# A change to a kernel

A Trainium2 kernel in raw Bass. Each change is traced through the code before it is run; then its result is given, and at the end why.

## The inputs

From the reference program:

~~~python
D_MODEL = 2048
BATCH = 1
SEQ = 256
DEPTH = 1
D_MIX = D_MODEL
D_POOL = D_MIX // 4
D_HYENA = 3 * D_MIX // 8
D_GMLP = D_MIX - D_POOL - D_HYENA
POOL_WINDOWS = (2, 4, 8, 16)
N_POOL_GROUPS = len(POOL_WINDOWS)
POOL_GROUP_DIM = D_POOL // N_POOL_GROUPS
HYENA_GROUP_DIM = 128
N_HYENA_GROUPS = D_HYENA // HYENA_GROUP_DIM
FILTER_BANDS = 16
FILTER_EMB = 1 + 2 * FILTER_BANDS
FILTER_HIDDEN = 64
DECAY_TARGET = 1e-2
FAST_DECAY_PCT = 0.3
SLOW_DECAY_PCT = 1.5
CHUNK = 128
GMLP_HEAD_DIM = 128
N_GMLP_HEADS = D_GMLP // GMLP_HEAD_DIM
D_IN_PROJ = D_POOL + 3 * D_HYENA + 2 * D_GMLP
D_FF = 5632
CONV_WIDTH = 3
RMS_EPS = 1e-6
LN_EPS = 1e-5
CHUNK_2 = 64
N_MEM = 256
NORM_EPS = 1e-6
NEG_INF = -1e30
A_HEADS = 8
A_HEAD_DIM = 128
A_WIDTH = A_HEADS * A_HEAD_DIM
A_LEFT_CHUNKS = 8
A_BAND = (A_LEFT_CHUNKS + 1) * CHUNK_2
REL_CLIP = 128
B_HEADS = 16
B_HEAD_DIM = 64
B_WIDTH = B_HEADS * B_HEAD_DIM
DECAY_LORA = 64
ICLR_LORA = 64
GN_EPS = 64e-5
C_HEADS = 4
C_HEAD_DIM = 256
def setup_inputs(seed=0):
    out = dict(first_inputs(seed))
    for name, value in second_inputs(seed + 1).items():
        if name != "x":
            out[name + "_2"] = value
    return out
def setup_inputs(seed=0):
    import zlib
    import numpy as np
    out = dict(_drawn_inputs(seed))
    spreads = {}
    factors = {'pool_b': 5.084,
     'hy_short_b': 6.621,
     'hy_filt_freq1': 8.0,
     'hy_filt_freq2': 8.0,
     'gm_ln_g': 2.891,
     'gm_ln_b': 7.042,
     'ffn_conv_b': 4.235,
     'a_q_g_2': 8.0,
     'a_k_g_2': 8.0,
     'b_mu_w_2': 64.0,
     'b_k_k_2': 64.0,
     'b_k_a_2': 12.271,
     'b_ln_b_2': 22.113,
     'mem_norm_g_2': 8.0,
     'c_q_g_2': 8.0,
     'c_k_g_2': 8.0,
     'a_rel_bias_2': 8.0,
     'b_w2_2': 5.691,
     'b_ln_w_2': 4.678}
    for name, (base, spread) in spreads.items():
        noise = np.random.default_rng([zlib.crc32(name.encode()), seed]).standard_normal(out[name].shape)
        drawn = base * np.exp(spread * noise) if base else spread * noise
        out[name] = jnp.asarray(drawn.astype(out[name].dtype))
    for name, factor in factors.items():
        out[name] = (out[name] * factor).astype(out[name].dtype)
    return out
~~~

## The kernel

This version passes the check below. Parts that the changes do not touch are left out, as marked.

~~~python
from contextlib import ExitStack, contextmanager
from itertools import count
import numpy as np
import concourse.bass as bass
from concourse import mybir
ALU = mybir.AluOpType
ACT = mybir.ActivationFunctionType
F32 = mybir.dt.float32
F32R = mybir.dt.float32r
AX_X = mybir.AxisListType.X
P = 128
T = 256
# ... lines 13 to 15 left out
D_HY = HY * P
FF_TILES = 5632 // P
FF_HALF = FF_TILES // 2
CHUNK = 64
NCH = T // CHUNK
# ... lines 21 to 29 left out
RING = 4
# ... lines 31 to 51 left out
NPAR = _at
# ... lines 53 to 62 left out
def const_tables():
# ... lines 64 to 66 left out
    eye = (r == c)
# ... lines 68 to 76 left out
def hyena_tables():
# ... lines 78 to 87 left out
    tt = np.linspace(0.0, 1.0, T, dtype=f32)[:, None]
# ... lines 89 to 94 left out
    decay = np.exp(-(tt * np.abs(deltas)[None, :]).astype(np.float64)).astype(f32)
    decay = decay.reshape(P, 2, D_HY)
# ... lines 97 to 122 left out
        before = {k: base.get(k, 0) + extra.get(k, 0) for k in keys}
# ... lines 124 to 132 left out
def build(nc, a):
    out_ap = a["out"]
    with ExitStack() as ctx:
# ... lines 136 to 139 left out
        banks = [ctx.enter_context(nc.psum_tensor(f"bank{i}", [P, 512], F32)) for i in range(8)]
# ... lines 141 to 144 left out
        par = sb("par", [P, NPAR])
# ... lines 146 to 154 left out
        def place(name, shape, at, dt=F32):
# ... lines 156 to 175 left out
        decay = place("decay", [P, 2, D_HY], 70 * K)
# ... lines 177 to 224 left out
        bd = {}
        at = 40 * K
# ... lines 227 to 233 left out
        decay_c = [place(f"m_decay{j}", [P, NCH, 1], 71 * K + 32 * j) for j in range(2)]
# ... lines 235 to 237 left out
        at = 80 * K
# ... lines 239 to 256 left out
        S = place("S", [P, 2, CHUNK], at)
        SA = place("SA", [P, 2, CHUNK], 19 * K)
        S_dec = place("S_dec", [P, CHUNK], at + 1024)
# ... lines 260 to 290 left out
        psum_for_dve = sem("psum_for_dve")
        psum_for_act = sem("psum_for_act")
# ... lines 293 to 338 left out
        def con_(name):
            s, n = CC[name]
            return con[:, s:s + n]
# ... lines 342 to 345 left out
        HALVES = (slice(0, 64), slice(64, P))
        STATE = (2, 6)
        OUT = (6, 2)
        def b64(bank):
            return banks[bank][:, 0:NCH * CHUNK].rearrange("p (c t) -> p c t", c=NCH)
        def upper64(bank):
            return banks[bank][:, T:T + NCH * CHUNK].rearrange("p (c t) -> p c t", c=NCH)
        def out_of(h):
            return banks[OUT[h]][HALVES[h], T:2 * T]
        def bcast(ap2d, n):
            return ap2d.unsqueeze(1).broadcast_to([P, n, ap2d.shape[1]])
# ... lines 357 to 359 left out
        def _(pool):
# ... lines 361 to 374 left out
            for c in range(4):
                cs = slice(4 * c, 4 * c + 4)
                pool.dma_start(memx[:, cs, :], a["memT"][:, cs, :]).then_inc(mem_in[c], 16)
# ... lines 378 to 383 left out
        def _(pe):
            n = Counts(pe)
            slots = count()
            def mm(out, lhsT, rhs, start=True, stop=True):
                return pe.matmul(out, lhsT, rhs, start=start, stop=stop, skip_group_check=True)
# ... lines 389 to 415 left out
            def from_dve(k=1):
                pe.wait_ge(dve_for_pe, n.next("dve", k))
            def from_act(k=1):
                pe.wait_ge(act_for_pe, n.next("act", k))
            def norm_sums(*accs, k=2):
# ... lines 421 to 424 left out
                m.then_inc(psum_for_act, 1)
# ... lines 426 to 430 left out
            mm(banks[3][0:64, 0:T], fw1[:, :], feat[:, :]).then_inc(psum_for_dve, 1)
# ... lines 432 to 434 left out
            mm(banks[3][0:64, 0:T], fw2[:, :], fh[3][:, :]).then_inc(psum_for_dve, 1)
# ... lines 436 to 438 left out
            def filter_products(c, *qs):
                for q in qs:
                    mm(banks[LAST_FILTER[c][q]][:, 0:384], by_parity(fh[3][:, :])[:, c, :],
                       fw3[:, q * 384:(q + 1) * 384]).then_inc(psum_for_dve, 1)
# ... lines 443 to 450 left out
            for tab, src in ((0, f_sum), (1, f_bwd)):
                for odd in range(2):
                    for c in range(2):
                        if tab and odd:
                            pe.wait_ge(even_kept, c + 1)
                        mm(banks[FILTER_BANKS[tab][odd][c]][:, 0:384], dft[:, tab, odd, 0:P],
                           src[:, odd, c * 384:(c + 1) * 384]).then_inc(psum_for_dve if odd else psum_for_act, 1)
# ... lines 458 to 461 left out
            for c in range(2):
                for half in range(2):
# ... lines 464 to 467 left out
                    m.then_inc(psum_for_act, 1)
# ... lines 469 to 471 left out
            for i, (f, c) in enumerate(((0, 0), (0, 1), (1, 0), (1, 1))):
# ... lines 473 to 479 left out
                m.then_inc(psum_for_dve, 1)
            group(0, h_hi, h_lo)
            from_dve(3)
            for j in range(HY):
# ... lines 484 to 487 left out
                if j % 2:
                    m.then_inc(psum_for_dve, 1)
            from_act()
            for j in range(HY):
                m = mm(banks[6][:, 0:T], con_("ones"), gv[:, j, :], j == 0, j == HY - 1)
            m.then_inc(psum_for_dve, 1)
            group(1, h_hi, h_lo)
            from_act()
            for j in range(HY):
                m = mm(banks[7][:, 0:T], con_("ones"), gsq[:, j, :], j == 0, j == HY - 1)
            m.then_inc(psum_for_act, 1)
            group(0, h_hi, h_lo)
            from_dve()
            for e in range(HY):
                for c in range(2):
                    i = 2 * c + e % 2
                    m = pe.transpose(banks[3 + e // 2][:, i * P:(i + 1) * P], gv[:, e, c * P:(c + 1) * P],
                                     con_("ident"))
                if e % 2:
                    m.then_inc(psum_for_act, 1)
# ... lines 508 to 510 left out
            for e in range(HY):
# ... lines 512 to 514 left out
                if e % 2:
                    m.then_inc(psum_for_dve, 1)
# ... lines 517 to 519 left out
            m.then_inc(psum_for_dve, 1)
# ... lines 521 to 525 left out
            tiles_in = [n.next("dve") for _ in range(8)]
            in_order = (dve_for_pe, tiles_in[1::2])
            def mean_square():
                pe.wait_ge(dve_for_pe, tiles_in[7])
                for t in range(2):
                    m = mm(banks[2][:, 0:T], con_("ones"), acc_x[:, t, :], t == 0, t == 1)
                m.then_inc(psum_for_act, 1)
            for half in range(2):
# ... lines 534 to 538 left out
                for q in range(4):
# ... lines 540 to 544 left out
                    for u in range(11):
# ... lines 546 to 551 left out
                        for kk in range(2):
                            for t in range(4):
                                o = p2(pair[t // 2])[:, t % 2, :]
                                wh, wl = wh4[:, kk, t * P:(t + 1) * P], wl4[:, kk, t * P:(t + 1) * P]
                                rh, rl = m_hi[:, 2 * u + kk, :], m_lo[:, 2 * u + kk, :]
                                mm(o, wh, rh, u == 0 and kk == 0 and t % 2 == 0, False)
                                mm(o, wh, rl, False, False)
                                m = mm(o, wl, rh, False, u == 10 and kk == 1 and t % 2 == 1)
# ... lines 560 to 562 left out
            ident = con_("ident")
            def channel_sums(src, bank=7):
                for s in range(2):
                    m = mm(banks[bank][:, 0:T], con_("ones"), src[:, s, :], s == 0, s == 1)
                m.then_inc(psum_for_act, 1)
# ... lines 568 to 570 left out
            def lora_products(*heads_):
                for j in heads_:
# ... lines 573 to 575 left out
                    mm(banks[5 + j % 2][:, 0:T], lora[64:128, j * P:(j + 1) * P], lt[64:128, :])\
                        .then_inc(psum_for_act, 1)
# ... lines 578 to 582 left out
            def values_turned(g):
# ... lines 584 to 590 left out
                m.then_inc(psum_for_act, 1)
# ... lines 592 to 596 left out
            group(MEM_BANKS[3], mh_hi, mh_lo, after={1: key_sums})
            group(MEM_BANKS[4], mh_hi, mh_lo, after={0: lora_and_keys, 1: lambda: lora_products(0, 1),
                                                     2: lambda: lora_products(2, 3), 3: lambda: lora_products(4, 5)})
            group(MEM_BANKS[5], mh_hi, mh_lo, after={0: lambda: lora_products(6, 7), 1: lambda: values_turned(0)})
# ... lines 601 to 621 stand in the diff
                if half != 1:
                    if k % 4 == 0:
                        pe.wait_ge(bank_read[bank], n.now(("fill", bank)))
                        n.next(("fill", bank))
# ... lines 626 to 629 left out
                for kk in {None: range(4), 0: range(2), 1: range(2, 4)}[half]:
                    for t in range(2):
                        wh = w_hi[slot][:, kk, t * P:(t + 1) * P]
                        wl = w_lo[slot][:, kk, t * P:(t + 1) * P]
                        rh, rl = hi[:, (k % 4) * UK + kk, :], lo[:, (k % 4) * UK + kk, :]
                        mm(o[:, t, :], wh, rh, k % 4 == 0 and kk == 0 and t == 0, False)
                        mm(o[:, t, :], wh, rl, False, False)
                        m = mm(o[:, t, :], wl, rh, False, k % 4 == 3 and kk == 3 and t == 1)
# ... lines 638 to 650 left out
                    two_halves(ones_r).then_inc(qk_sums, 1)
            def chain_of(w):
                def sa_of(c):
                    return SA[:, c % 2, :] if c else w["SA0"][:, 0, :]
# ... lines 655 to 677 stand in the diff
                        hs = HALVES[h]
# ... lines 679 to 684 stand in the diff
                state, output, solve = chain_of(chains[1 - g % 2])
                m = {name: of(t) for name, t in bd.items()}
                a_ = lambda hs, c: small["a"][hs, c * CHUNK:(c + 1) * CHUNK]
                v_ = lambda hs, c: small["v"][hs, c * CHUNK:(c + 1) * CHUNK]
                units(0)
                from_dve()
# ... lines 691 to 701 stand in the diff
                t.then_inc(psum_for_act, 1)
                units(1)
                if chain:
# ... lines 705 to 722 stand in the diff
                    from_dve()
# ... lines 724 to 732 stand in the diff
                units(3)
                if chain:
                    from_dve()
# ... lines 736 to 746 stand in the diff
                if chain:
                    from_dve()
# ... lines 749 to 767 stand in the diff
                from_dve()
                for i, o in enumerate((0, P, 2 * P)):
                    t = pe.transpose(banks[7][:, i * P:(i + 1) * P], prb[:, o:o + P], ident)
                t.then_inc(psum_for_act, 1)
                units(6)
                if chain:
                    from_dve()
# ... lines 775 to 781 stand in the diff
                mm(banks[5][:, 0:P], av_t[:, 0, :], prt[:, 0:P])
                mm(banks[5][:, P:T], av_t[:, 0, :], prt[:, P:T], True, False)
                mm(banks[5][:, P:T], av_t[:, 1, :], prt[:, T:T + P], False, True).then_inc(psum_for_dve, 1)
# ... lines 785 to 791 stand in the diff
                    units(8)
                    if chain:
                        squares_sum()
                    from_act(2)
# ... lines 796 to 800 left out
            def squares_sum():
                from_dve()
                mm(banks[5][:, 0:T], head_r[:, :], g_hi[:, :], True, False)
                mm(banks[5][:, 0:T], head_r[:, :], g_lo[:, :], False, True).then_inc(psum_for_act, 1)
            def last_chain(units):
# ... lines 806 to 829 left out
                output(3).then_inc(psum_for_act, 1)
# ... lines 831 to 848 left out
            def scores(h):
# ... lines 850 to 854 left out
                m.then_inc(psum_for_dve, 1)
            def weights_turned(h):
# ... lines 857 to 863 left out
                m.then_inc(psum_for_act, 1)
            def attended(h):
# ... lines 866 to 870 left out
                m.then_inc(psum_for_dve, 1)
# ... lines 872 to 911 left out
        def _(sp):
            sp.dma_start(par[:, 0:KT], a["par"][:, 0:KT]).then_inc(gain_in, 16)
            for s in range(RING):
# ... lines 915 to 918 left out
                cs = slice(4 * s + 2 * (s == 0), 4 * s + 4)
                sp.dma_start(x[:, cs, :], a["xT"][:, cs, :]).then_inc(x_in[s], 16)
            sp.dma_start(con[:, :], a["con"]).then_inc(tab_in, 16)
            sp.dma_start(par[:, KT:NPAR], a["par"][:, KT:NPAR]).then_inc(tab_in, 16)
            at = RING
            for first, units in ((RING, FIRST_BLOCK - RING), (MEM_AT, 12), (FIRST_BLOCK, U_LORA), (MEM_AT + 12, 20),
                                 (FIRST_BLOCK + U_LORA, U_RA + U_C), (MEM_AT + U_MEM, U_MERGE + U_OUT)):
                with sp.Fori(0, units // RING) as i:
                    for s in range(RING):
                        sp.wait_ge(split_done, i * RING + (at + s - RING + 1))
# ... lines 929 to 937 left out
        def _(act):
# ... lines 939 to 942 left out
            def copy(out, in_, scale=1.0):
                return act.activation(out, in_, ACT.Copy, scale=scale)
            def split():
# ... lines 946 to 950 left out
                copy(w_hi[slot][:, :, :], raw[slot][:, :, :]).then_inc(hi_done, 1)
# ... lines 952 to 956 left out
            def psum(k=1):
                act.wait_ge(psum_for_act, n.next("psum", k))
            def from_dve(k=1):
                act.wait_ge(dve_for_act, n.next("dve", k))
            def to_pe(ins):
                ins.then_inc(act_for_pe, 1)
            def to_dve(ins):
                ins.then_inc(act_for_dve, 1)
            def squares(src, sq, arrived):
                for c in range(4):
                    act.wait_ge(arrived[c], 16)
                    cs = slice(4 * c, 4 * c + 4)
# ... lines 969 to 972 left out
            def high_halves(f, hi, with_units=False, quarters=range(4)):
                for c in quarters:
                    if with_units:
                        split()
                    cs = slice(4 * c, 4 * c + 4)
# ... lines 978 to 989 left out
            for quarters in ((0,), (1, 2), (3,), ()):
                split()
                for c in quarters:
                    cs = slice(4 * c, 4 * c + 4)
# ... lines 994 to 999 left out
            copy(head_r[:, :], con_("head_ones")).then_inc(ones_rounded, 1)
# ... lines 1001 to 1113 left out
            def memory_high(q, u):
                if q == 1 and u < 4:
                    cs = slice(4 * u, 4 * u + 4)
# ... lines 1117 to 1145 left out
            def keys_kept(g):
                b = mem_bank(g)
                to_pe(act.activation(msq[:, :, :], b, ACT.Square))
                copy(mk[:, 2 * g:2 * g + 2, :], b).then_inc(bank_read[MEM_BANKS[g]], 1)
# ... lines 1150 to 1153 left out
            def values_kept(g):
                copy(cpair[:, :, :], mem_bank(4 + g)).then_inc(bank_read[MEM_BANKS[4 + g]], 1)
            def values_turned(g):
                psum()
                to_pe(copy(mvt[:, :, g * 2 * P:(g + 1) * 2 * P], banks[2][:, :].rearrange("p (c t) -> p c t", c=2)))
# ... lines 1159 to 1166 left out
            to_dve(act.activation(root3[:, :], root3[:, :], ACT.Sqrt, bias=con_("eps12"), scale=1.0 / D))
# ... lines 1168 to 1186 left out
            copy(lx[:, 1:257], p2(1)[:, 0, :]).then_inc(bank_read[1], 1)
# ... lines 1188 to 1195 left out
            act.activation(spare[:, 0:1], con_("eps6"), ACT.Sigmoid)
# ... lines 1197 to 1209 left out
            to_dve(copy(spare[:, 1:2], yall[:, 0, 0:1]))
# ... lines 1211 to 1222 left out
            def flat(t):
                return t[:, :, :].rearrange("p c t -> p (c t)")
            def keep(dst, src):
                psum()
                to_pe(copy(flat(dst), src[:, 0:NCH * CHUNK]))
            ep4 = small["ep"][:, :].rearrange("p (c t) -> p c t", c=NCH)
            def heads(k, g, par):
# ... lines 1230 to 1233 left out
                if k == 3:
                    copy(small["pr"][:, 1:257], p2(0)[:, 0, :])
                    copy(small["pk"][:, 1:257], p2(0)[:, 1, :]).then_inc(bank_read[0], 1)
                if k == 7:
                    act.wait_ge(keys_ready, n.next("keys"))
                    to_dve(copy(s_hi[:, :, :], sqrk[:, :, :]))
                    copy(small["pv"][:, 1:257], p2(1)[:, 0, :])
# ... lines 1241 to 1244 left out
                if k == 11:
# ... lines 1246 to 1248 left out
                    copy(qk[:, :, :], p2(0)).then_inc(bank_read[0], 1)
                if k == 13:
                    act.wait_ge(qk_sums, n.now("qk"))
                    to_dve(act.activation(flat(qr), banks[7][:, :], ACT.Sqrt, bias=con_("eps6"), scale=1.0 / P))
                    cg_ = yall[:, 8 + g, :]
                    cg4 = cg_.rearrange("p (c t) -> p c t", c=NCH)
                    rate = float(np.exp(-0.5))
                    act.activation(decay_c[par][:, :, :], cg4[:, :, CHUNK - 1:CHUNK], ACT.Exp, scale=-rate)
                    act.activation(ep4[:, :, 1:65], cg4, ACT.Exp, scale=-rate)
                    to_dve(act.activation(small["en"][:, :], cg_, ACT.Exp, scale=rate))
                if k == 15:
                    to_pe(copy(avf[:, :], p2(1)[:, 0, :]))
                    to_dve(act.activation(az[:, :], p2(1)[:, 1, :], ACT.Tanh, scale=0.5))
            def queries(k):
                split()
                if k % 4 == 3:
# ... lines 1265 to 1267 left out
                    copy(cqs[:, 2 * h:2 * h + 2, :], p2(b)).then_inc(bank_read[b], 1)
            def late(units, par, chain=True, tail=False):
                w = chains[par]
                psum()
                copy(flat(w["Vt"]), banks[7][:, T:2 * T])
                to_pe(copy(flat(av_t), banks[7][:, 0:T]))
# ... lines 1274 to 1281 stand in the diff
                from_dve()
                act.activation(prb[:, 0:P], prb[:, 0:P], ACT.Exp, bias=stat[:, 2:3], accum_out=stat[:, 4:5])
                to_dve(act.activation(prb[:, P:3 * P], prb[:, P:3 * P], ACT.Exp, bias=stat[:, 3:4],
# ... lines 1285 to 1291 stand in the diff
                keep(bd["Nt"], banks[4])
                units(4)
                keep(bd["b3"], banks[4])
                psum()
                to_pe(copy(prt[:, :], banks[7][:, 0:3 * P]))
# ... lines 1297 to 1303 stand in the diff
                units(7)
                if tail:
                    output_root()
                    for k in range(8, 11):
# ... lines 1308 to 1321 left out
            def squared_outputs():
                psum()
                for h in range(2):
                    act.activation(small["gsq"][HALVES[h], :], out_of(h), ACT.Square)
                for h in range(2):
                    act.activation(g_hi[HALVES[h], :], out_of(h), ACT.Square)
                copy(small["o"][HALVES[0], :], out_of(0))
                to_dve(copy(small["o"][HALVES[1], :], out_of(1)))
            def output_root():
                psum()
                to_dve(act.activation(small["groot"][:, :], banks[5][:, 0:T], ACT.Sqrt, bias=con_("eps_gn"),
# ... lines 1333 to 1347 left out
            def query_roots(h):
                psum()
                act.activation(croots[:, h, :], banks[7][:, 0:T], ACT.Sqrt, bias=con_("eps6"), scale=1.0 / (2 * P))\
# ... lines 1351 to 1361 left out
            def weights_kept(h):
                psum()
                to_pe(copy(flat(cpt[h]), banks[4][:, :]))
            def y_high(c):
                to_dve(copy(ya_hi[:, 4 * c:4 * c + 4, :], yall[:, 4 * c:4 * c + 4, :]))
# ... lines 1367 to 1373 left out
            act.activation(spare[:, 0:1], con_("eps6"), ACT.Exp)
# ... lines 1375 to 1382 left out
            act.activation(spare[:, 0:1], con_("eps6"), ACT.Exp)
# ... lines 1384 to 1404 left out
            with n.loop(4, land(36) | {"unit": 36, "dve": 2, ("fill", 0): 6, ("fill", 1): 6}) as i:
                for j in range(2):
# ... lines 1407 to 1415 left out
                    to_dve(copy(mg_hi[:, bass.ds(i * 4 + 2 * j, 2), :], macc[:, :, :], 0.5))
# ... lines 1417 to 1419 left out
        def _(dve):
# ... lines 1421 to 1432 left out
            def psum(k=1):
                dve.wait_ge(psum_for_dve, n.next("psum", k))
            def from_act(k=1):
                dve.wait_ge(act_for_dve, n.next("act", k))
            def step(ins):
                ins.then_inc(dve_step, 1)
                n.next("step")
            def settle():
                dve.wait_ge(dve_step, n.now("step"))
            def to_pe(ins):
                ins.then_inc(dve_for_pe, 1)
                n.next("to_pe")
# ... lines 1445 to 1455 left out
            def tt(out, x_, y_, op):
                return dve.tensor_tensor(out, x_, y_, op)
            def stt(out, x_, s, y_, op0, op1):
                return dve.scalar_tensor_tensor(out, x_, s, y_, op0, op1)
            def ts(out, x_, s0, s1=None, op0=ALU.mult, op1=None):
                return dve.tensor_scalar(out, x_, s0, s1, op0) if op1 is None else \
                    dve.tensor_scalar(out, x_, s0, s1, op0, op1)
# ... lines 1463 to 1473 left out
            def normalised(src, gain, f, hi, lo, rt, with_units=False, quarters=range(4)):
# ... lines 1475 to 1479 left out
                for c in quarters:
# ... lines 1481 to 1484 left out
                    cs = slice(4 * c, 4 * c + 4)
# ... lines 1486 to 1542 left out
            def hyena(p):
# ... lines 1544 to 1550 left out
                last = taps([dst[:, j + s, :] for s in range(2)], b, [col("hy_w", 2 * p + s) for s in range(2)],
# ... lines 1552 to 1592 left out
            for tab, dst in enumerate((k_re, k_im)):
                for c in range(2):
                    dve.wait_ge(even_kept, 2 * tab + c + 1)
                    psum()
                    cs = slice(c * 384, (c + 1) * 384)
# ... lines 1598 to 1608 left out
            for i, (f, c) in enumerate(((0, 0), (0, 1), (1, 0), (1, 1))):
                psum()
                zr, zi = (banks[3 + 2 * (i % 2) + k][:, 0:384] for k in range(2))
                cs = slice(c * 384, (c + 1) * 384)
# ... lines 1613 to 1780 left out
            def memory_low(q, u):
# ... lines 1782 to 1785 left out
                for c in range(4):
# ... lines 1787 to 1792 left out
                    if (q, u) == MEM_LOW[c]:
                        cs = slice(4 * c, 4 * c + 4)
# ... lines 1795 to 1842 left out
            step(ts(root3[:, :], banks[2][:, 0:T], 1e-6))
# ... lines 1844 to 1860 left out
            to_act(stt(lt[:, :], lt[:, :], col("mu_wa"), lx[:, 1:T + 1], ALU.mult, ALU.add))
# ... lines 1862 to 1864 left out
            ep4 = small["ep"][:, :].rearrange("p (c t) -> p c t", c=NCH)
            def residual_normed(ts_):
                for t in ts_:
                    step(stt(x[:, t, :], x[:, t, :], col("norm_final", t), root2[:, :], ALU.mult, ALU.mult))
            a4, b4_ = (t.rearrange("p g (c t) -> p (g c) t", t=CHUNK)
                        for t in (yall[:, 8:16, :], ping[:, :, :]))
            def prefix(k):
                src, dst = ((a4, b4_), (b4_, a4))[k % 2]
                s = 1 << k
                step(tt(dst[:, :, s:CHUNK], src[:, :, s:CHUNK], src[:, :, 0:CHUNK - s], ALU.add))
                step(dve.tensor_copy(dst[:, :, 0:s], src[:, :, 0:s]))
                settle()
            def c4(t):
                return t.rearrange("p (c t) -> p c t", c=NCH)
            def flat(t):
                return t[:, :, :].rearrange("p c t -> p (c t)")
            sm = small
            shift = lambda t: (sm[t][:, 0:T], sm[t][:, 1:T + 1])
            ident4 = bcast(con_("ident64"), NCH)
            def rw_of(g):
                return lambda c: col("rwkv", g * RW_COLS + c)
            def keys_of(g):
# ... lines 1887 to 1894 left out
                step(stt(sm["r"][:, :], sm["t0"][:, :], rw(MU_R), now, ALU.mult, ALU.add))
                step(stt(sm["k0"][:, :], sm["k2"][:, :], rw(MU_K), nowk, ALU.mult, ALU.add))
                settle()
                step(ts(sm["kk"][:, :], sm["k0"][:, :], rw(K_K)))
                step(ts(sm["t0"][:, :], icl_g, 1.0, rw(K_A), ALU.subtract, ALU.mult))
                settle()
                step(tt(sm["sq"], sm["kk"][:, :], sm["kk"][:, :], ALU.mult))
                step(stt(sm["k2"][:, :], sm["t0"][:, :], 1.0, sm["k0"][:, :], ALU.add, ALU.mult))
                settle()
                stt(sm["rk"], sm["r"][:, :], rw(R_K), sm["k2"][:, :], ALU.mult, ALU.mult)\
                    .then_inc(keys_ready, 1)
                n.next("keys")
            def heads(k, g, par):
                w = chains[par]
# ... lines 1909 to 1912 left out
                if k == 8:
# ... lines 1914 to 1918 left out
                    read(stt(sm["k0"][:, :], sm["k0"][:, :], 1.0, p2(1)[:, 1, :], ALU.add, ALU.mult), 1)
                    settle()
                    step(stt(sm["v"][:, :], sm["t0"][:, :], rw_of(g)(MU_V), now, ALU.mult, ALU.add))
                if k == 10:
                    dve.wait_ge(head_sums, n.next("sums"))
                    to_act(ts(sm["sq"], banks[7][:, 0:T], 1e-24, None, ALU.max))
                    settle()
                    tt(sm["rk"], banks[7][:, T:2 * T], sm["v"][:, :], ALU.mult).then_inc(sums_read, 1)
                if k == 11:
# ... lines 1928 to 1930 left out
                    step(tt(sm["kk"][:, :], sm["kk"][:, :], sm["sq"], ALU.mult))
# ... lines 1932 to 1934 left out
                    step(tt(sm["t0"][:, :], sm["kk"][:, :], icl_g, ALU.mult))
                if k == 13:
# ... lines 1937 to 1939 left out
                    step(dve.tensor_copy(flat(w["bon"]), sm["rk"]))
                    step(dve.tensor_copy(flat(w["bz"]), sm["k0"][:, :]))
                    from_act(2)
                    step(stt(c4(sm["a"][:, :]), c4(sm["kk"][:, :]), -1.0, ep4[:, :, 0:CHUNK], ALU.mult, ALU.mult))
                    step(tt(bd["b"][:, :, :], c4(sm["t0"][:, :]), c4(sm["en"][:, :]), ALU.mult))
                    step(tt(bd["k"][:, :, :], c4(sm["k2"][:, :]), c4(sm["en"][:, :]), ALU.mult))
                    to_pe(tt(w["r"][:, :, :], c4(sm["r"][:, :]), ep4[:, :, 1:CHUNK + 1], ALU.mult))
# ... lines 1947 to 1951 left out
                return yall[:, bass.ds(i, 1), :].rearrange("p o t -> p (o t)")
            def chain_of(par):
                w, decay = chains[par], decay_c[par]
                def first_state():
# ... lines 1956 to 1966 stand in the diff
                        sent(tt(SA[hs, c % 2, :], banks[STATE[h]][hs, 0:CHUNK], w["SA0"][hs, c, :], ALU.add))
                def state(c):
                    psum()
                    settle()
                    for h, sent in ((0, step), (1, to_pe)):
                        hs = HALVES[h]
                        sent(stt(S[hs, (c + 1) % 2, :], banks[STATE[h]][hs, 0:CHUNK], decay[hs, c, :], S_dec[hs, :],
# ... lines 1974 to 1978 left out
            def normed_output(g, par):
                w = chains[par]
# ... lines 1981 to 1984 left out
                step(ts(sm["gk"][:, :], sm["gk"][:, :], rw_of(g)(LN_W), rw_of(g)(LN_B), ALU.mult, ALU.add))
                settle()
                step(tt(sm["gk"][:, :], sm["gk"][:, :], flat(w["bon"]), ALU.add))
                settle()
                step(stt(y_tile(g + 8), sm["gk"][:, :], 0.5, flat(w["bz"]), ALU.mult, ALU.mult))
            def prepares(g):
                return lambda k: heads(k, g, g % 2)
            def late(units, g, par, chain=True, prepare=None):
                w = chains[par]
                first_state, solved, state = chain_of(1 - par)
                from_act()
                read(stt(az[:, :], az[:, :], 1.0, p2(1)[:, 1, :], ALU.add, ALU.mult), 1)
# ... lines 1997 to 1999 left out
                step(tt(bd["Nt"][:, :, :], b64(3), bcast(con_("upper_in"), NCH), ALU.mult))
                step(tt(bd["Kt"][:, :, :], b64(5), bcast(con_("upper"), NCH), ALU.mult))
                psum()
                step(tt(bd["N"][:, :, :], b64(4), bcast(con_("lower_in"), NCH), ALU.mult))
                to_pe(tt(bd["No"][:, :, :], b64(4), bcast(con_("lower_out"), NCH), ALU.mult))
                settle()
                to_pe(tt(bd["Q"][:, :, :], bd["Nt"][:, :, :], ident4, ALU.add))
                step(dve.reciprocal(flat(qr), flat(qr)))
                settle()
                step(stt(qk[:, 0, :], qk[:, 0, :], col("aq_g"), qr[:, 0, :], ALU.mult, ALU.mult))
# ... lines 2010 to 2015 stand in the diff
                units(0)
                units(1)
                if chain:
                    state(1)
                settle_pe()
# ... lines 2021 to 2026 stand in the diff
                dve.wait_ge(bias_used, n.now("bias") + 1)
                step(dve.memset(prb[0:64, 64:P], NEG))
                to_pe(dve.memset(prb[0:64, P + 192:3 * P], NEG))
# ... lines 2030 to 2034 left out
                to_act(ts(stat[:, 2:4], stat[:, 0:2], -1.0))
                if chain:
                    solved(2)
# ... lines 2038 to 2050 stand in the diff
                step(ts(prb[:, 0:P], prb[:, 0:P], stat[:, 6:7]))
                to_pe(ts(prb[:, P:3 * P], prb[:, P:3 * P], stat[:, 7:8]))
                units(4)
                if chain:
# ... lines 2055 to 2057 left out
                to_pe(tt(bd["F"][:, :, :], bd["F"][:, :, :], b64(3), ALU.add))
# ... lines 2059 to 2061 left out
                to_pe(tt(bd["F"][:, :, :], bd["F"][:, :, :], b64(3), ALU.add))
                psum()
                dve.wait_ge(bank_read[1], n.now(("fill", 1)))
                step(stt(y_tile(g), banks[5][:, 0:T], 0.5, az[:, :], ALU.mult, ALU.mult))
# ... lines 2066 to 2071 left out
                if prepare:
                    for k in range(8, 13):
                        units(k)
                    if chain:
                        normed_output(g - 1, 1 - par)
# ... lines 2077 to 2079 left out
                first_state, solved, state = chain_of(par)
# ... lines 2081 to 2089 left out
                normed_output(g - 1, 1 - par)
# ... lines 2091 to 2097 left out
                normed_output(g, par)
# ... lines 2099 to 2147 left out
            def query_scaled(h):
# ... lines 2149 to 2151 left out
                for s in range(2):
                    q = cqs[:, 2 * h + s, :]
                    m = stt(q, q, col("cq_g", s), croots[:, h, :], ALU.mult, ALU.mult)
                    (step(m) if s == 0 else m.then_inc(query_normed, 1))
            def largest():
# ... lines 2157 to 2160 left out
                to_act(ts(cstat[:, 2:4], cstat[:, 0:2], -1.0 / 16))
            def softmax():
# ... lines 2163 to 2165 left out
                step(ts(cp[:, 0, :], cp[:, 0, :], cstat[:, 6:7]))
                to_pe(ts(cp[:, 1, :], cp[:, 1, :], cstat[:, 7:8]))
            def y_low_quarter(c, sent=step):
                from_act()
                cs = slice(4 * c, 4 * c + 4)
# ... lines 2171 to 2249 left out
def lay_out(v):
# ... lines 2251 to 2285 left out
    par = np.zeros((P, NPAR), np.float32)
    def put(name, cols, at=0):
# ... lines 2288 to 2317 left out
    dft, feat, decay, inv = hyena_tables()
# ... lines 2319 to 2347 left out
~~~

## The check

Each version is built for the chip and then run in the instruction-level simulator with its race detector on. The run must end, and the outputs must be finite and agree with the reference within bounds. A version can fail by a data race, a semaphore race, a deadlock, NaN or inf, wrong values, a read of memory that it has not written, or a refusal by the build. The simulator fills memory that was never written with NaN and refuses most reads of bytes that still belong to an earlier tile.

## Change 1, to the kernel above

~~~diff
--- before.py
+++ after.py
@@ -601,21 +601,22 @@
             group(MEM_BANKS[6], mh_hi, mh_lo, after={1: lambda: values_turned(1)})
             group(MEM_BANKS[7], mh_hi, mh_lo, after={1: lambda: values_turned(2)})
             def product(out, lhs, rhs):
-                return lambda hs, c: mm(out[hs, c, :], lhs(hs, c), rhs(hs, c))
+                return lambda g, c: mm(out[HALVES[g], c, :], lhs(HALVES[g], c), rhs(HALVES[g], c))
+            def across(out, lhs, rhs):
+                return lambda g, c: mm(out[HALVES[1 - g], c, :], lhs(HALVES[g], c), rhs(HALVES[g], c))
             def of(t):
                 return lambda hs, c: t[hs, c, :]
             def eye(hs, c):
                 return con_("ident64")[hs, :]
             def less_mean(hs, c):
                 return con_("center")[hs, hs]
-            def corners(*products):
-                n_, last = len(products), [None] * len(products)
-                for j in range(n_):
-                    turns = [(j, 0), ((j + 1) % n_, 1)]
-                    for c in range(NCH):
-                        for i, h in (turns if j == 0 else turns[::-1]):
-                            last[i] = products[i](HALVES[h], c)
+            def turn(*items):
+                for c in range(NCH):
+                    last = [p(g, c) for p, g in items]
                 return last
+            def corners(p, q):
+                turn((p, 0), (q, 1))
+                return turn((p, 1), (q, 0))
             part_slot = []
             def part(k, half=None, hi=h_hi, lo=h_lo, banks_of=(0, 1, 0, 1)):
                 bank = banks_of[k // 4]
@@ -655,23 +656,17 @@
                 def state(c):
                     for h in range(2):
                         hs = HALVES[h]
-                        mm(banks[STATE[h]][hs, 0:CHUNK], w["Bt"][hs, c, :], sa_of(c)[hs, :], True, False)
-                    for h in range(2):
-                        hs = HALVES[h]
-                        t = mm(banks[STATE[h]][hs, 0:CHUNK], w["Kk"][hs, c, :], w["Vt"][hs, c, :], False, True)
+                        t = mm(banks[STATE[h]][hs, 0:CHUNK], w["Bt"][hs, c, :], sa_of(c)[hs, :])
                     t.then_inc(psum_for_dve, 1)
                 def output(c):
                     cs = slice(c * CHUNK, (c + 1) * CHUNK)
                     for h in (1, 0):
                         hs = HALVES[h]
-                        mm(out_of(h)[:, cs], sa_of(c)[hs, :], w["BKb"][hs, c, :], True, False)
+                        t = mm(out_of(h)[:, cs], sa_of(c)[hs, :], w["BKb"][hs, c, :], False, not c)
                     if c:
                         for h in (1, 0):
                             hs = HALVES[h]
-                            mm(out_of(h)[:, cs], S[hs, c % 2, :], w["r"][hs, c, :], False, False)
-                    for h in (1, 0):
-                        hs = HALVES[h]
-                        t = mm(out_of(h)[:, cs], w["Vt"][hs, c, :], w["BKk"][hs, c, :], False, True)
+                            t = mm(out_of(h)[:, cs], S[hs, c % 2, :], w["r"][hs, c, :], False, True)
                     return t
                 def solve(c):
                     for h in range(2):
@@ -679,6 +674,9 @@
                         t = mm(banks[STATE[h]][hs, 0:CHUNK], w["sol"][hs, c, :], S[hs, c % 2, :])
                     t.then_inc(psum_for_dve, 1)
                 return state, output, solve
+            def values_out(w):
+                return lambda g, c: mm(out_of(1 - g)[:, c * CHUNK:(c + 1) * CHUNK], w["Vt"][HALVES[g], c, :],
+                                       w["BKk"][HALVES[g], c, :], c == 0, False)
             def late(units, g):
                 w = chains[g % 2]
                 chain = g > 0
@@ -691,11 +689,13 @@
                 if chain:
                     state(0)
                     output(0)
-                p, q = corners(product(b64(3), m["b"], a_), product(b64(5), m["k"], a_))
+                nt, kt = product(b64(3), m["b"], a_), across(b64(5), m["k"], a_)
+                n_, vt = product(b64(4), a_, m["b"]), across(upper64(7), v_, less_mean)
+                turn((nt, 0), (kt, 0), (n_, 1), (vt, 1))
+                p, q, r, _ = turn((nt, 1), (kt, 1), (n_, 0), (vt, 0))
                 p.then_inc(psum_for_dve, 1)
                 q.then_inc(psum_for_dve, 1)
-                p, q = corners(product(b64(4), a_, m["b"]), product(upper64(7), v_, less_mean))
-                p.then_inc(psum_for_dve, 1)
+                r.then_inc(psum_for_dve, 1)
                 from_act()
                 for c in range(2):
                     t = pe.transpose(banks[7][:, c * P:(c + 1) * P], avf[:, c * P:(c + 1) * P], ident)
@@ -705,18 +705,23 @@
                     from_dve()
                     solve(1)
                 from_dve()
-                p, q = corners(product(b64(3), m["Nt"], m["N"]), product(b64(4), m["N"], m["Nt"]))
+                n2, n2t = product(b64(3), m["Nt"], m["N"]), product(b64(4), m["N"], m["Nt"])
+                kk = across(upper64(5), m["k"], eye)
+                turn((n2, 0), (kk, 0), (n2t, 1))
+                p, _, q = turn((n2, 1), (kk, 1), (n2t, 0))
                 p.then_inc(psum_for_act, 1)
                 q.then_inc(psum_for_act, 1)
                 from_dve()
                 from_act()
-                p, q = corners(product(b64(5), m["Kt"], of(w["Vt"])), product(b64(7), m["b"], eye))
+                p, q = corners(across(b64(5), m["Kt"], of(w["Vt"])), product(b64(7), m["b"], of(w["r"])))
                 p.then_inc(psum_for_act, 1)
-                q.then_inc(psum_for_act, 1)
+                q.then_inc(psum_for_dve, 1)
                 from_act(2)
-                p, q = corners(product(b64(3), m["b1"], m["Q"]), product(b64(4), m["b2"], m["b1"]))
-                p.then_inc(psum_for_dve, 1)
-                q.then_inc(psum_for_act, 1)
+                n4, q2 = product(b64(4), m["b2"], m["b1"]), product(b64(3), m["b1"], m["Q"])
+                turn((n4, 1), (q2, 0))
+                p, q = turn((n4, 0), (q2, 1))
+                p.then_inc(psum_for_act, 1)
+                q.then_inc(psum_for_dve, 1)
                 units(2)
                 from_dve()
                 if chain:
@@ -724,9 +729,13 @@
                     state(1)
                     output(1)
                 from_dve()
-                from_act(3)
-                p, q = corners(product(b64(3), m["b3"], m["Q"]), product(b64(4), a_, eye))
+                from_act(2)
+                q4, at = product(b64(3), m["b3"], m["Q"]), product(b64(4), a_, eye)
+                bkk = across(upper64(5), m["k"], of(w["r"]))
+                turn((q4, 0), (bkk, 0), (at, 1))
+                p, r, q = turn((q4, 1), (bkk, 1), (at, 0))
                 p.then_inc(psum_for_dve, 1)
+                r.then_inc(psum_for_dve, 1)
                 q.then_inc(psum_for_act, 1)
                 mm(banks[7][:, 0:P], qk[:, 0, 0:P], qk[:, 1, 0:P])
                 mm(banks[7][:, P:P + T], qk[:, 0, P:T], qk[:, 1, :]).then_inc(psum_for_dve, 1)
@@ -736,11 +745,15 @@
                     solve(2)
                 from_dve()
                 from_act()
-                p, q = corners(product(b64(3), m["No"], m["Q"]), product(b64(4), m["Q"], m["No"]))
+                mt, mn = product(b64(3), m["No"], m["Q"]), product(b64(4), m["Q"], m["No"])
+                kv = across(upper64(5), of(w["Kk"]), of(w["Vt"]))
+                turn((mt, 0), (kv, 0), (mn, 1))
+                p, q, r = turn((mt, 1), (kv, 1), (mn, 0))
                 p.then_inc(psum_for_dve, 1)
-                q.then_inc(psum_for_act, 1)
-                from_dve()
-                p, q = corners(product(b64(5), m["Q"], m["At"]), product(b64(7), m["Q"], m["AkV"]))
+                q.then_inc(psum_for_dve, 1)
+                r.then_inc(psum_for_act, 1)
+                from_dve()
+                p, q = corners(product(b64(3), m["Q"], m["At"]), product(b64(7), m["Q"], m["AkV"]))
                 p.then_inc(psum_for_act, 1)
                 q.then_inc(psum_for_act, 1)
                 units(4)
@@ -749,19 +762,15 @@
                     state(2)
                     output(2)
                 from_dve()
-                from_act()
+                from_act(2)
                 p, q = corners(product(b64(3), m["b2"], m["b1"]), product(b64(4), m["b1"], m["b2"]))
                 p.then_inc(psum_for_act, 1)
                 q.then_inc(psum_for_act, 1)
-                from_act(2)
-                p, q = corners(product(b64(5), m["b"], of(w["r"])), product(b64(7), m["k"], of(w["r"])))
-                p.then_inc(psum_for_dve, 1)
-                q.then_inc(psum_for_dve, 1)
                 units(5)
                 if chain:
                     from_dve()
                     solve(3)
-                from_act(2)
+                from_act(3)
                 p, q = corners(product(b64(3), m["N"], m["F"]), product(b64(4), m["Nt"], m["N"]))
                 p.then_inc(psum_for_dve, 1)
                 q.then_inc(psum_for_act, 1)
@@ -775,7 +784,7 @@
                     output(3).then_inc(psum_for_act, 1)
                 from_dve()
                 from_act()
-                p, q = corners(product(b64(3), m["b3"], m["F"]), product(b64(4), m["k"], eye))
+                p, q = corners(product(b64(3), m["b3"], m["F"]), product(b64(4), m["b"], eye))
                 p.then_inc(psum_for_dve, 1)
                 q.then_inc(psum_for_act, 1)
                 from_act()
@@ -785,7 +794,9 @@
                 units(7)
                 from_dve()
                 from_act()
-                p, q = corners(product(b64(3), m["Y"], m["F"]), product(b64(4), m["F"], m["Kt"]))
+                sol, sa0 = product(b64(3), m["Y"], m["F"]), product(b64(4), m["F"], m["Kt"])
+                turn((sol, 0), (values_out(w), 0), (sa0, 1), (values_out(w), 1))
+                p, q = turn((sol, 1), (sa0, 0))
                 p.then_inc(psum_for_act, 1)
                 q.then_inc(psum_for_act, 1)
                 if g < HEADS_A - 1:
@@ -1274,8 +1285,8 @@
                 units(0)
                 keep(bd["b1"], banks[3])
                 keep(bd["b2"], banks[4])
+                copy(flat(w["Kk"]), banks[5][:, T:2 * T])
                 keep(bd["AkV"], banks[5])
-                keep(w["Bt"], banks[7])
                 keep(bd["b3"], banks[4])
                 units(1)
                 keep(bd["At"], banks[4])
@@ -1285,7 +1296,7 @@
                                       accum_out=stat[:, 5:6]))
                 units(2)
                 keep(bd["b1"], banks[4])
-                keep(bd["Y"], banks[5])
+                keep(bd["Y"], banks[3])
                 keep(bd["Kt"], banks[7])
                 units(3)
                 keep(bd["N"], banks[3])
@@ -1297,7 +1308,7 @@
                 units(5)
                 if chain:
                     squared_outputs()
-                keep(w["Kk"], banks[4])
+                keep(w["Bt"], banks[4])
                 units(6)
                 keep(w["sol"], banks[3])
                 keep(w["SA0"], banks[4])
@@ -1956,11 +1967,12 @@
                     psum()
                     for h, sent in ((0, step), (1, to_pe)):
                         hs = HALVES[h]
-                        sent(ts(S[hs, 1, :], banks[STATE[h]][hs, 0:CHUNK], decay[hs, 0, :]))
+                        sent(stt(S[hs, 1, :], banks[STATE[h]][hs, 0:CHUNK], decay[hs, 0, :], w["Kk"][hs, 0, :],
+                                 ALU.mult, ALU.add))
                 def solved(c):
                     settle_pe()
                     if c < NCH - 1:
-                        step(ts(S_dec[:, :], S[:, c % 2, :], decay[:, c, :]))
+                        step(stt(S_dec[:, :], S[:, c % 2, :], decay[:, c, :], w["Kk"][:, c, :], ALU.mult, ALU.add))
                     psum()
                     for h, sent in ((0, step), (1, to_pe)):
                         hs = HALVES[h]
@@ -2010,6 +2022,8 @@
                 to_pe(stt(qk[:, 1, :], qk[:, 1, :], col("ak_g"), qr[:, 1, :], ALU.mult, ALU.mult))
                 if chain:
                     solved(1)
+                psum()
+                step(tt(w["BKb"][:, :, :], b64(7), bcast(con_("upper_eq"), NCH), ALU.mult))
                 settle_pe()
                 psum()
                 to_pe(tt(bd["Q"][:, :, :], bd["Q"][:, :, :], b64(3), ALU.add))
@@ -2021,6 +2035,8 @@
                 psum()
                 to_pe(tt(bd["Q"][:, :, :], bd["Q"][:, :, :], b64(3), ALU.add))
                 psum()
+                step(tt(w["BKk"][:, :, :], upper64(5), bcast(con_("upper_eq"), NCH), ALU.mult))
+                psum()
                 dve.wait_ge(bias_in, 16 * n.next("bias"))
                 stt(prb[:, :], banks[7][:, 0:3 * P], float(P) ** -0.5, bias_t[:, :], ALU.mult, ALU.add)\
                     .then_inc(bias_used, 1)
@@ -2038,13 +2054,12 @@
                 psum()
                 step(dve.tensor_copy(bd["b2"][:, :, :], b64(3)))
                 to_pe(tt(bd["F"][:, :, :], b64(3), ident4, ALU.add))
+                psum()
+                step(tt(w["Kk"][:, :, :], upper64(5), decay_c[par][:, :, :].broadcast_to([P, NCH, CHUNK]), ALU.mult))
                 units(2)
                 units(3)
                 if chain:
                     state(2)
-                psum(2)
-                step(tt(w["BKb"][:, :, :], b64(5), bcast(con_("upper_eq"), NCH), ALU.mult))
-                step(tt(w["BKk"][:, :, :], b64(7), bcast(con_("upper_eq"), NCH), ALU.mult))
                 from_act()
                 step(dve.reciprocal(stat[:, 6:8], stat[:, 4:6]))
                 settle()
~~~

### Trace

1. The diff, hunk by hunk.
 - `product` now takes a half index. `across` puts head g's result on the other half. `turn` and `corners` set the order.
 - Chain: `state` and `output` lose their V matmuls, `output` runs with start False, and `values_out` writes banks 6 and 2, columns T:2T.
 - PE `late`: `kt` and `vt` go across; `kk`, `bkk` and `kv` are new products in `upper64(5)`; `w["r"]` feeds bank 7 earlier; Y moves to bank 3; Bt moves to the late slot on bank 4; `from_act` counts and the engine of several increments change.
 - ACT `late`: a plain copy `w["Kk"]` from bank 5 upper replaces the Bt keep; Y comes from bank 3; Bt comes from bank 4.
 - DVE: `first_state` and `solved` add `w["Kk"]`; BKb, BKk and the scaled Kk are read earlier, from b64(7), upper64(5) and upper64(5).

2. Halves: do the swapped layouts meet again? `kt`, `vt`, `kk` and `bkk` leave head g on rows `HALVES[1 - g]`. AkV is `across(b64(5), m["Kt"], of(w["Vt"]))`: rows g hold head 1-g in both operands, and the result lands on rows 1-g, so AkV is unswapped. `kv` works the same way from Kk and Vt. `values_out` contracts rows g (head 1-g) into `out_of(1 - g)`, which is correct.

3. State algebra: the old form was decay*(S + Bt·SA + K·V). The new one is `stt(S_dec, S, decay, Kk, mult, add)` with Kk holding decay*kv, then STATE*decay + S_dec. The values agree, and `first_state` does the same with S = 0.

4. Accumulation with start False: does another start clear the output's bits? `out_of(0)` is bank 6 rows 0-63 and `out_of(1)` is bank 2 rows 64-127. `state` and `solve` start in bank 2 rows 0-63 and bank 6 rows 64-127. The Trainium skill's PSUM page makes a start clear a whole bank, but only on the 32-partition quadrants written, so these do not meet. `values_out` starts at c = 0; c = 1..3 find clear bits and overwrite; the next head's `output` adds. It must follow `squared_outputs`, which reads those banks; the count in step 5 places it after the Bt keep, which ACT issues after those reads.

5. ACT-to-PE counts for one head. ACT sends, in order: avf (from `heads`, k = 15), av_t, b1, b2, AkV, b3, At, b1, Y, Kt, N, Nt, b3, prt, Bt, sol, SA0 (N and Nt from partly hidden lines). PE takes: 1 (avf, before the transposes), 1 (av_t, before AkV), 2 (b1, b2), 2 (AkV, b3), 1 (At), 2 (b1, Y), 3 (Kt, N, Nt), 1 (b3), 1 (prt), 1 (Bt), 2 (sol, SA0). The totals match and each operand is ready for its product, so no starvation shows here.

6. DVE-to-PE counts, middle head with a chain. DVE sends, from the No product on: No, Q (Nt + I), qk, `solved(1)`, Q += b3 (first), `state(1)`, Q += b3 (second), the prb memset, `solved(2)`, F. PE takes, from n2/n2t on: No, Q, one after `units(2)` (qk), one for `state(1)` (`solved(1)`), one before q4 (first Q), one for `solve(2)` (`state(1)`), one before mt/mn/kv (second Q), one before Q·At and Q·AkV (memset). The last pairing fits its use: the memset follows the DVE read of bank 7 into prb, and Q·AkV overwrites bank 7.

7. DVE waits on PSUM: the nt, kt, n increments stay three. Then come BKb (bank 7), first Q, second Q, BKk, prb, the b2/F block, Kk. PE increments dve in the order bank 7 q, q2, q4, bkk r, bank 7 qk, mt, kv. The orders agree, chain increments aside.

8. Bank 5, first pass. PE runs `turn((n2, 1), (kk, 1), (n2t, 0))`, then `q.then_inc(psum_for_act, 1)`. ACT waits for q in `keep(bd["b2"], banks[4])` and then issues `copy(flat(w["Kk"]), banks[5][:, T:2 * T])`. The kk matmuls precede q in PE order, and MATMULs complete in program order, so the data is there.
 What holds PE off bank 5 during that copy? Next on PE are `from_dve()` (Q, step 6), `from_act()` (av_t, step 5) and then `across(b64(5), m["Kt"], of(w["Vt"]))`, writing bank 5 columns 0:T on both halves. The av_t increment comes before `units(0)` on ACT, ahead of the b1 and b2 keeps and of the copy. Q on DVE depends on nt, not on Kk. The copy carries no increment, and the next ACT increment it could hide behind is AkV's, which itself needs the product. So an ACT read and a PE write of bank 5, same quadrants, are unordered. The columns differ, but the PSUM page says disjoint columns of one bank and quadrant still collide and that hardware does not arbitrate.

9. Bank 5, second pass. `bkk` fills `upper64(5)`. DVE reads it in `step(tt(w["BKk"], upper64(5), ...))`, issued after `to_pe(tt(bd["Q"], bd["Q"], b64(3), ALU.add))`, the second Q. PE then needs the second Q, by the `from_dve()` after `solve(2)`, and At, by `from_act()`. It goes to `turn((mt, 0), (kv, 0), (mn, 1))`, and `kv` writes `upper64(5)`.
 Does either wait cover the BKk read? The second Q's increment fires before BKk is even issued. At is an ACT copy out of bank 4, which waits only on PE. The memset that does follow BKk is taken one `from_dve()` later. So kv overwrites the very bytes DVE is reading, with nothing between them. If PE is early, BKk takes kv's numbers as well.
 For the first head, without a chain, `state(1)` and `solve(2)` both drop out and the pairing is unchanged.

10. Bank 5, third pass: the scaled Kk reads upper64(5) after F's `to_pe`. The next PE write of bank 5 is the av product, behind the DVE increment for the prb scaling, which is issued later than that step. This place is covered.

11. Bank 7: BKb reads b64(7) on DVE. The next PE write there is qk into `banks[7][:, 0:P]`, after the first Q's `from_dve()`, and BKb precedes that Q on DVE with a `settle_pe()` between. This is ordered.

12. Row tiles in each `turn`: banks 3 and 5 against 4 and 7, 3 and 5 against 4, 3 and 2 against 4 and 6. The two row halves of one turn never share a bank.

13. Weighing. Layout, algebra, accumulation and counts hold, so a hang is unlikely. Steps 8 and 9 each leave a PSUM pair unordered: an ACT read against a PE write in bank 5, then a DVE read against a PE write of identical bytes. No semaphore orders either pair on any schedule, so a race detector should meet the bank 5 conflict of step 8 first, with step 9 next. Wrong values could follow but would come later. The forecast is a data race.

Verdict before the run: it fails with a data race (chance of passing: 5 in 100).

### Result

The version failed with a data race.

~~~text
PsumBankConflict: PSUM bank conflict (core 0): Activation READ(bank5) and the earlier PE WRITE(bank5) both use PSUM bank 5, partitions 0-31, and nothing orders them: the earlier instruction is PE instruction #10221 and engine Activation is only synchronized with PE instructions through #10206.
Prior Instruction I-6928 :  PE Matmult out=[dt.float32@bank5_set+192:[[512, 64], [1, 64]]] in=[dt.float32@m_Vt0_136_set+16576:[[256, 64], [1, 64]], dt.float32@m_Kt_129_set+16576:[[256, 64], [1, 64]]] start_tensor_calc=True stop_tensor_calc=True tile_size=(64, 64) tile_position=(64, 0)  update:S[psum_for_act]++1
Current Instruction I-18413 : ACT Activation out=[dt.float32@m_Kk0_138_set:[[256, 128], [1, 256]]] in=[dt.float32@bank5_set+256:[[512, 128], [1, 256]], 0, 1, 0] func=ActivationFunctionType.Copy 
~~~

## Trying a fix

Step 8 found it: ACT I-18413 is the Kk copy from bank5+256, PE I-6928 the AkV write at bank5+192, #10221 against #10206. The copy must finish before that product. Step 9's BKk read needs the same; Q·At also overwrites bank 3 before F reads it.

~~~diff
--- before.py
+++ after.py
@@ -713,9 +713,8 @@
                 q.then_inc(psum_for_act, 1)
                 from_dve()
-                from_act()
+                from_act(3)
                 p, q = corners(across(b64(5), m["Kt"], of(w["Vt"])), product(b64(7), m["b"], of(w["r"])))
                 p.then_inc(psum_for_act, 1)
                 q.then_inc(psum_for_dve, 1)
-                from_act(2)
                 n4, q2 = product(b64(4), m["b2"], m["b1"]), product(b64(3), m["b1"], m["Q"])
                 turn((n4, 1), (q2, 0))
@@ -754,13 +753,13 @@
                 r.then_inc(psum_for_act, 1)
                 from_dve()
+                if chain:
+                    from_dve()
+                    state(2)
+                    output(2)
+                from_dve()
                 p, q = corners(product(b64(3), m["Q"], m["At"]), product(b64(7), m["Q"], m["AkV"]))
                 p.then_inc(psum_for_act, 1)
                 q.then_inc(psum_for_act, 1)
                 units(4)
-                if chain:
-                    from_dve()
-                    state(2)
-                    output(2)
-                from_dve()
                 from_act(2)
                 p, q = corners(product(b64(3), m["b2"], m["b1"]), product(b64(4), m["b1"], m["b2"]))
@@ -1285,6 +1284,7 @@
                 units(0)
                 keep(bd["b1"], banks[3])
-                keep(bd["b2"], banks[4])
+                psum()
                 copy(flat(w["Kk"]), banks[5][:, T:2 * T])
+                to_pe(copy(flat(bd["b2"]), banks[4][:, 0:NCH * CHUNK]))
                 keep(bd["AkV"], banks[5])
                 keep(bd["b3"], banks[4])
@@ -2034,7 +2034,7 @@
                 settle_pe()
                 psum()
+                psum()
+                step(tt(w["BKk"][:, :, :], upper64(5), bcast(con_("upper_eq"), NCH), ALU.mult))
                 to_pe(tt(bd["Q"][:, :, :], bd["Q"][:, :, :], b64(3), ALU.add))
-                psum()
-                step(tt(w["BKk"][:, :, :], upper64(5), bcast(con_("upper_eq"), NCH), ALU.mult))
                 psum()
                 dve.wait_ge(bias_in, 16 * n.next("bias"))
~~~

The b2 increment now follows the Kk copy and PE takes it before AkV; the second Q's increment follows the BKk read; Q·At comes after F's increment. Every engine keeps its totals and the order of its increments. The new waits rest only on products already issued, and `units(4)` still follows the Y and Kt products, so a deadlock is unlikely. Left-out lines, and a further bank conflict behind these, remain the risk. Chance of passing: 77 in 100.

The patched version passed the check.

The pass fits all three places mended, though no hunk was run alone, and the patched version was not run on a chip. The patch cures the races. AkV now waits for b1 and b2, the second Q for the BKk read, and Q·At for F. "Every engine keeps its totals and the order of its increments" holds per semaphore only: PE's `state(2)` increment now precedes the Q·At and Q·AkV ones. Pairing the wait with F leans on left-out lines.

## Why change 1 failed

The rule is by bank and partitions, whichever columns are touched; the Trainium skill's PSUM page adds that the hardware raises an error without arbitrating. A chip would be harmed whenever such accesses overlap in time.

Before the change ACT's first copy from bank 5 in `late` was the AkV keep, which waits for its own product. There was no copy between b2 and AkV to leave uncovered.

The BKk read falls under the same rule, and more plainly, since `kv` replaces the bytes being read.

Bank 3 held a third pair that the trace did not find. DVE reads mt into b2 and F after the memset, while PE took only the memset before `product(b64(3), m["Q"], m["At"])`. Before the change that product went to bank 5, and bank 3 was next written behind F's increment. A producer's wait has to cover the last reader of the bank it moves to.

The trace in hindsight. The forecast was right. Step 8 decided it: it named the exact pair, the wait that falls short, and the disjoint columns that do not save it. Step 6 is wrong that its last pairing fits its use: the memset covers bank 7 but not bank 3, which step 13's count of two leaves out. The patched version takes F's increment before that product. The recount of step 5 gives 17 ACT sends and 17 takes.

No run reported step 9's fault or the bank 3 pair. The printed code supports both. The patched version does not have step 9's fault, since DVE now issues BKk ahead of the second Q, whose increment PE takes before `kv`.

Step 6's memset pairing leans partly on left-out lines; step 5's N and Nt keeps do not, since both are printed. The first run does not settle the layout and accumulation closings of steps 2 to 4. The passing run, which leaves those lines as the change wrote them, agrees with them.

To carry over. When a read of a PSUM bank by ACT or DVE is added or moved, or a product is moved to another bank, check that PE's waits before its next matmul into that bank cover every earlier read of the same bank and quadrants, since disjoint columns give no protection.
